# Two-layer transformer trunk with mixed attention heads and routed expert feed-forward

A Trainium2 kernel in raw Bass, and a series of changes to it. Each change is traced through the code, then its result is given.

The kernel carries 256 tokens of width 1024 through two layers, each with normalisation, 16 attention heads, an output projection, and a router followed by gated experts. Every engine runs its own instruction stream: the tensor engine fills eight PSUM banks, the vector and scalar engines do the arithmetic and empty the banks, and queues on the sync engine load weights into a six-slot ring. The class `Banks` plans each use of a bank outside the expert lots ahead of time and orders it with a full and a free semaphore per bank. The attention loops are software pipelines over heads, ordered by counts such as `max_ready`, `exp_ready` and `p_ready`. Experts run in lots of four inside device loops, with extra rounds when some expert holds more than 32 tokens.

## The inputs

The reference program's inputs, by name, type and shape:

~~~text
x: float32 [1, 256, 1024]
norm_mix: float32 [2, 1024]
norm_ffn: float32 [2, 1024]
norm_final: float32 [1024]
rel_bias_table: float32 [32, 8]
w_in_even: float32 [1, 1024, 1184]
g_mla_q: float32 [1, 256]
g_mla_kv: float32 [1, 128]
w_mla_qb: float32 [1, 256, 768]
w_mla_kvb: float32 [1, 128, 1024]
swa_sinks: float32 [1, 8]
w_out_even: float32 [1, 1024, 1024]
w_in_odd: float32 [1, 1024, 3072]
w_out_odd: float32 [1, 1024, 1024]
moe_w_group: float32 [2, 1024, 4]
moe_b_group: float32 [2, 4]
moe_w_router: float32 [2, 1024, 32]
moe_b_router: float32 [2, 32]
moe_w_gate: float32 [2, 32, 1024, 256]
moe_w_up: float32 [2, 32, 1024, 256]
moe_w_down: float32 [2, 32, 256, 1024]
~~~

## The kernel

This version passes the check below. Parts that the changes do not touch are left out, as marked.

~~~python
from contextlib import ExitStack
import numpy as np
import concourse.bass as bass
from concourse import mybir
F32 = mybir.dt.float32
I32 = mybir.dt.int32
ALU = mybir.AluOpType
ACT = mybir.ActivationFunctionType
AX = mybir.AxisListType
P = 128
T = 256
TT = T // P
D = 1024
KD = D // P
HALF = D // 2
HEADS = 8
HD = 64
DEPTH = 2
EPS = 1e-6
NEG = -1e30
MLA_QR, MLA_KVR, ROPE = 256, 128, 32
MLA_SCALE = float(HD + ROPE) ** -0.5
HEAD_SCALE = float(HD) ** -0.5
WINDOW = 128
BUCKETS, MAX_DIST = 32, 2048
GROUPS, PER_GROUP = 4, 8
EXPERTS = GROUPS * PER_GROUP
NR = GROUPS + EXPERTS
FE = 256
SLOTS = 32
LOT = P // SLOTS
LOTS = EXPERTS // LOT
ROUNDS = T // SLOTS
BUILDS = LOTS + 1
RING = 6
SLOT_COLS = KD * HALF
BLK = T + P
def shape_constants():
# ... lines 39 to 51 left out
    freqs = (np.float32(10000.0) ** (-np.arange(0, ROPE, 2, dtype=np.float32) / np.float32(ROPE))).astype(np.float32)
    ang = np.arange(T, dtype=np.float32)[None, :] * freqs[:, None]
    cos, sin = np.cos(ang).astype(np.float32), np.sin(ang).astype(np.float32)
    one = np.ones((HD, T), np.float32)
    parts["qrope"] = np.concatenate([one, cos, cos, sin, -sin])
    parts["kcos"] = np.concatenate([one, cos, cos, cos, cos])
    parts["ksin"] = np.concatenate([one, -sin, sin, sin, -sin])
    k2, k1 = t[None, :], q[None, :]
    parts["causal"] = np.concatenate([np.where(k2 <= p + P, 0.0, NEG), np.where(k1 <= p, 0.0, NEG)], 1)
    parts["strict"] = np.concatenate([np.where(k2 < p + P, 0.0, NEG), np.where(k1 < p, 0.0, NEG)], 1)
    carry = np.ones((P, BLK))
    carry[:, [T - 1, BLK - 1]] = 0.0
    parts["carry"] = carry
    at, n = {}, 0
    for name, a in parts.items():
        at[name] = (n, n + a.shape[1])
        n += a.shape[1]
    return np.ascontiguousarray(np.concatenate([np.asarray(a, np.float32) for a in parts.values()], 1)), at
def distance_constants():
    dist = T - 1 - np.arange(BLK)
    n = np.maximum(dist, 0)
    exact = BUCKETS // 2
# ... lines 74 to 82 left out
PAR = {}
# ... lines 84 to 88 left out
PAR_COLS = _n
class Banks:
    def __init__(self, nc, ctx):
        self.t = [ctx.enter_context(nc.psum_tensor(f"bank{i}", [P, 512], F32)) for i in range(8)]
        self.full = [ctx.enter_context(nc.semaphore(f"bank{i}_full")) for i in range(8)]
        self.free = [ctx.enter_context(nc.semaphore(f"bank{i}_free")) for i in range(8)]
        self.uses = [0] * 8
        self.at = {}
    def plan(self, key, bank):
        self.at[key] = (bank, self.uses[bank])
        self.uses[bank] += 1
    def begin(self, pe, key):
        b, n = self.at[key]
        if n:
            pe.wait_ge(self.free[b], n)
        return self.t[b]
    def written(self, ins, key):
        ins.then_inc(self.full[self.at[key][0]], 1)
    def read(self, eng, key):
        b, n = self.at[key]
        eng.wait_ge(self.full[b], n + 1)
        return self.t[b]
    def taken(self, eng, key):
        b, n = self.at[key]
        eng.wait_ge(self.free[b], n + 1)
    def release(self, ins, key):
        ins.then_inc(self.free[self.at[key][0]], 1)
class Steps:
    def __init__(self, sem):
        self.sem, self.n = sem, 0
    def __call__(self, eng, ins):
        self.n += 1
        ins.then_inc(self.sem, 1)
        eng.wait_ge(self.sem, self.n)
def trunk(nc, x, stream, kvb, router_w, params, table, consts, onehot, masks, w_gate, w_up, w_down, out, at):
    ctx = ExitStack()
    with ctx:
        def sb(name, shape, dt=F32):
            return ctx.enter_context(nc.sbuf_tensor(name, shape, dt))
        sems = {}
        def sem(name):
            if name not in sems:
                sems[name] = ctx.enter_context(nc.semaphore(name))
            return sems[name]
        B = Banks(nc, ctx)
        bank = B.t
        bias_rows = nc.dram_tensor("bias_rows", [2, HEADS, P * (BLK + 1)], F32, kind="Internal").ap()
# ... lines 136 to 168 left out
        hT = sb("hT", [P, 2, P])
        def view(tile, a, shape):
            flat = tile[:, :, :].rearrange("p a b -> p (a b)")[:, a:a + int(np.prod(shape))]
            names = " ".join("abc"[:len(shape)])
            sizes = dict(zip("abc"[1:], shape[1:]))
            return flat.rearrange(f"p ({names}) -> p {names}", **sizes) if len(shape) > 1 else flat
        junk = view(kT, 0, [D])
        oT = view(u, 0, [KD, T])
        low, lowsq = sc[:, :, 0:T], pr[:, :, 0:T]
        lowr, krt = cs[:, :, 0:T], pt[:, :, 0:T]
        rt = view(v1, 0, [16, TT, EXPERTS])
        sel = view(v2, 0, [TT, P])
        wsel = view(v2, TT * P, [TT * 2, P])
        wT = view(v2, 3 * TT * P, [T])
        xg = view(bias, 0, [KD, P])
        part = view(bias, D, [2, 512])
        ys = view(bias, 2 * D, [2, HALF])
        def c(name, rows_=slice(0, P)):
            return con[rows_, at[name][0]:at[name][1]]
        def pcol(name, k=None):
            a, b = PAR[name]
            return par[:, a:b] if k is None else par[:, a + k:a + k + 1]
        ident, ones = c("ident"), c("ones")
        def win(s):
            return ring[:, s, :].rearrange("p (k n) -> p k n", k=KD)
        B.plan("rows", 7)
        upto = []
        for l in range(DEPTH):
# ... lines 197 to 215 left out
            for n in range(2 * HEADS):
                B.plan(("s", l, n), n % 3)
                B.plan(("t", l, n), 3 + n % 2)
                if n % 2 == 0:
                    B.plan(("o", l, n // 2), 5 + (n // 2) % 3)
            for i in range(4):
                B.plan(("out", l, i), i)
            for b in range(4):
                B.plan(("uT", l, "ffn", b), 4 + b)
            B.plan(("route parts", l), 1)
            B.plan(("route", l), 0)
            B.plan(("rank", l), 2)
            upto.append(list(B.uses))
        moe1 = [2 + LOTS] * 4 + [3 + LOTS] * 2
        moe0 = [1] * RING
        land = {("in", 0): [0] * RING, ("moe", 0): [16] * RING,
                ("in", 1): [16 + 32 * LOTS] * RING, ("out", 1): [32 + 32 * LOTS] * RING,
                ("moe", 1): [32 + 32 * LOTS] * 4 + [48 + 32 * LOTS] * 2}
        def arrived(eng, phase, s):
            eng.wait_ge(sem(f"slot{s}_landed"), land[phase][s] + 16)
# ... lines 236 to 259 left out
        PLACING = 3
        AWAY = -65536.0
        def h_complete(eng, i):
            if i == 0:
                eng.wait_ge(sem("x_loaded"), 16 * TT)
            elif i % 2:
                for b in range(4):
                    B.taken(eng, ("out", i // 2, b))
            else:
                eng.wait_ge(sem(f"moe_added{i // 2 - 1}"), 1)
        def pv_done(eng, l, n):
            if n % 2 == 0:
                eng.wait_ge(sem(f"pv_even{l}"), n // 2 + 1)
            else:
                B.read(eng, ("o", l, n // 2))
        def swa_head(n):
            return (n - HEADS) // 2 + 4 * (n % 2)
        def in1_reads(eng, e, which):
            dst = ([qT[:, 2 * i:2 * i + 2, :] for i in (0, 1)] + [kT[:, 2 * i:2 * i + 2, :] for i in (0, 1)]
                   + [v1[:, i, :] for i in range(TT)]
                   + [qT[:, 4 + 2 * i:6 + 2 * i, :] for i in (0, 1)] + [kT[:, 4 + 2 * i:6 + 2 * i, :] for i in (0, 1)]
                   + [v2[:, i, :] for i in range(TT)])
            for i in range(12):
                if i % 2 == which:
                    src = B.read(eng, ("in1", i))
                    o = dst[i]
                    s = src[:, :] if i in (4, 5, 10, 11) else src[:, :].rearrange("p (c t) -> p c t", c=2)
                    if which:
                        ins = e.activation(o, s, ACT.Copy)
                    else:
                        ins = e.tensor_copy(o, s)
                    B.release(ins, ("in1", i))
        def act_lot(act, q, it):
            for e in range(LOT):
                act.wait_ge(q.freed[e], q.free_base[e] + 1 + it)
                if e >= 2:
                    act.wait_ge(q.summed, it * LOT + (e - 1))
                nc.scalar.activation(part[:, e % 2, :], bank[e % 2][:, :], ACT.Copy).then_inc(q.part_ready, 1)
            act.wait_ge(q.summed, it * LOT + LOT)
            nc.scalar.activation(sil[:, :, :], bank[2][:, 0:2 * P].rearrange("p (j s) -> p j s", j=2),
                                 ACT.Silu).then_inc(q.silu_ready, 1)
            act.wait_ge(q.y_done, it + 1)
            nc.scalar.activation(ys[:, 0, :], bank[4][:, :], ACT.Copy).then_inc(q.y0_ready, 1)
        def route(dve, V, l, step):
            NG = GROUPS
            def wide(a, n):
                return a.unsqueeze(2).broadcast_to([P, TT, n])
            src = B.read(dve, ("route parts", l))
            V.tensor_copy(part[0:NR, 0, 0:T], src[0:NR, 0:T]).then_inc(sem("logits0_ready"), 1)
            src = B.read(dve, ("route", l))
            dve.sem_inc(B.free[B.at[("route parts", l)][0]], 1)
            rb = pcol(f"rbias{l}").unsqueeze(1).broadcast_to([P, TT, NR])
            ins = V.tensor_tensor(lg[:, :, :], src[:, 0:TT * HD].rearrange("p (t n) -> p t n", t=TT)[:, :, 0:NR],
                                  rb, ALU.add)
            B.release(ins, ("route", l))
            B.taken(dve, ("route", l))
            G, E = lg[:, :, 0:NG], lg[:, :, NG:]
            best = rt[:, 0, :, 0:8]
            def col(i):
                return best[:, :, i]
            step(dve, V.tensor_reduce(col(0), G, AX.X, ALU.max))
            V.tensor_tensor(rt[:, 1, :, 0:NG], G, wide(col(0), NG), ALU.subtract).then_inc(sem(f"glog_ready{l}"), 1)
            def first_max(x_, top, order, n_, tmp, mark):
                for tt in range(TT):
                    ins = V.scalar_tensor_tensor(out=tmp[:, tt, :], in0=x_[:, tt, :], scalar=best[:, tt, top:top + 1],
                                                 in1=order, op0=ALU.is_equal, op1=ALU.mult)
                step(dve, ins)
                step(dve, V.tensor_reduce(col(1), tmp, AX.X, ALU.max))
                step(dve, V.tensor_tensor(mark, tmp, wide(col(1), n_), ALU.is_equal))
# ... lines 329 to 338 left out
            first_max(rt[:, 4, :, :], 3, c("first32"), EXPERTS, rt[:, 5, :, :], rt[:, 7, :, :])
            V.tensor_tensor(mem[:, :, :], rt[:, 6, :, :], rt[:, 7, :, :], ALU.add).then_inc(sem("members"), 1)
            V.tensor_tensor(st[:, 10:12], col(3), col(2), ALU.subtract).then_inc(sem(f"gap_ready{l}"), 1)
            def marked(dst, i, values):
                for tt in range(TT):
                    ins = V.tensor_tensor_reduce(rt[:, 8 + i, tt, :], rt[:, 6 + i, tt, :], values(tt), 1.0, 0.0,
                                                 ALU.mult, ALU.add, dst[:, tt, i:i + 1])
                return ins
# ... lines 347 to 362 left out
        def count_rounds(dve, V, l, step):
            step(dve, V.tensor_scalar(rt[:, 10, 0, 0:ROUNDS - 1], c("limits"), st[:, 14:15], None, ALU.is_lt))
            step(dve, V.tensor_reduce(st[:, 15:16], rt[:, 10, 0, 0:ROUNDS - 1], AX.X, ALU.add))
            V.tensor_scalar(nrounds[:, :], st[:, 15:16], 1.0, None, ALU.add).then_inc(sem(f"rounds_known{l}"), 1)
        def placing(V, later):
            over, pos, under = rt[:, 11, :, 0:2], rt[:, 12, :, 0:2], rt[:, 13, :, 0:2]
            V.tensor_scalar(over, rank[:, :, :], float(SLOTS), AWAY, ALU.is_ge, ALU.mult)
            ins = V.tensor_tensor(pos, base[:, :, :], rank[:, :, :], ALU.add)
            if later:
                yield V.tensor_scalar(under, rank[:, :, :], 0.0, AWAY, ALU.is_lt, ALU.mult)
                yield V.tensor_tensor(over, over, under, ALU.add)
            else:
                yield ins
            yield V.tensor_tensor(cur[:, :, :], pos, over, ALU.add)
        def place(dve, V, step):
            for ins in placing(V, False):
                step(dve, ins)
        def next_round(dve, V, l, r):
            s = sem(f"round_step{l}")
            n = (r - 1) * (PLACING + 1)
            V.tensor_scalar(rank[:, :, :], rank[:, :, :], float(SLOTS), None, ALU.subtract).then_inc(s, 1)
            dve.wait_ge(s, n + 1)
            for k, ins in enumerate(placing(V, True)):
                ins.then_inc(s, 1)
                dve.wait_ge(s, n + k + 2)
        def pick(dve, V, q, n):
# ... lines 389 to 396 left out
            for tt in range(TT):
                for i in range(2):
                    ins = V.tensor_scalar(wsel[:, 2 * tt + i, :], c("iota"), cur[:, tt, i:i + 1],
                                          gate[:, tt, i:i + 1], ALU.is_equal, ALU.mult)
            ins.then_inc(q.wsel_built, 1)
            dve.wait_ge(q.wsel_built, n + 1)
            V.tensor_scalar(cur[:, :, :], cur[:, :, :], float(P), None, ALU.subtract).then_inc(q.sel_step, 1)
            dve.wait_ge(q.sel_step, n * 2 + 2)
            V.memset(st[:, 9:10], 0.0)
        def dve_lot(dve, V, q, it, n):
            l = q.l
            gain = par[:, PAR[f"gffn{l}"][0]:PAR[f"gffn{l}"][1]]
            for hf in range(2):
                dve.wait_ge(q.gathered, it * 2 + (hf + 1))
                ks = slice(4 * hf, 4 * hf + 4)
                V.tensor_tensor(xg[:, ks, :], bank[(3, 2)[hf]][:, :].rearrange("p (k s) -> p k s", k=4),
                                gain[:, ks].unsqueeze(2).broadcast_to([P, 4, P]), ALU.mult).then_inc(q.x_ready, 1)
            dve.wait_ge(q.w_turned, it + 1)
            V.tensor_copy(wT[:, :], bank[4][:, 0:T]).then_inc(q.w_ready, 1)
            pick(dve, V, q, n)
            dve.wait_ge(q.silu_ready, it + 1)
            V.tensor_tensor(hT[:, :, :], sil[:, :, :], bank[2][:, 2 * P:4 * P].rearrange("p (j s) -> p j s", j=2),
                            ALU.mult).then_inc(q.h_ready, 1)
            dve.wait_ge(q.freed[RING - 1], q.free_base[RING - 1] + 1 + it)
            V.tensor_copy(ys[:, 1, :], bank[5][:, :]).then_inc(q.y1_ready, 1)
            for hf in range(2):
                for tt in range(TT):
                    dve.wait_ge(q.combined, it * 4 + (2 * hf + tt + 1))
                    dst = h[:, tt, hf * HALF:(hf + 1) * HALF]
                    V.tensor_tensor(dst, dst, bank[6 + tt][:, :], ALU.add).then_inc(q.added, 1)
        def pe_lot(pe, q, it, n):
            def mm(o, lhsT, rhs, start, stop, **kw):
                return nc.tensor.matmul(o, lhsT, rhs, start=start, stop=stop, **kw)
            pe.wait_ge(q.sel_built, n + 1)
# ... lines 431 to 441 left out
            def total(e):
                pe.wait_ge(q.part_ready, it * LOT + (e + 1))
                for j in range(4):
                    ins = mm(bank[2][:, j * P + e * SLOTS:j * P + (e + 1) * SLOTS],
                             part[:, e % 2, j * P:(j + 1) * P], c("stack"), True, True)
                ins.then_inc(q.summed, 1)
# ... lines 448 to 487 left out
            def up_loads(q, it, g):
                for e in range(LOT):
                    sp.wait_ge(q.freed[e], q.free_base[e] + it)
                    half = ring[:, e, :].rearrange("p (w n) -> p w n", w=2)
                    for w, src in enumerate((w_gate, w_up)):
                        one = src[q.l, bass.ds(g * LOT + e, 1)].rearrange("e (p k) f -> p (e k f)", k=KD)
                        sp.dma_start(half[:, w, :], one).then_inc(q.landed[e], 16)
            def down_loads(q, it, g):
                for pair in range(LOT // 2):
                    s = LOT + pair
                    sp.wait_ge(q.freed[s], q.free_base[s] + it)
                    half = ring[:, s, :].rearrange("p (e j n) -> p e j n", e=2, j=2)
                    for e in range(2):
                        one = w_down[q.l, bass.ds(g * LOT + 2 * pair + e, 1)]
                        sp.dma_start(half[:, e], one.rearrange("e (j p) d -> p (e j) d", p=P))\
                          .then_inc(q.landed[s], 16)
            def expert_loads(q, it, g):
                up_loads(q, it, g)
                down_loads(q, it, g)
            def more_rounds(l):
                sp.wait_ge(sem(f"rounds_known{l}"), 1)
                r_end = sp.value_load(nrounds[0:1, 0:1], min_val=1, max_val=ROUNDS)
                with sp.If(r_end > 1):
                    for s in range(RING):
                        sp.wait_ge(main[l].freed[s], main[l].free_base[s] + LOTS * (l + 1))
                    with sp.Fori(1, r_end) as r:
                        with sp.Fori(0, LOTS) as g:
                            expert_loads(more[l], (r - 1) * LOTS + g, g)
                    sp.wait_ge(sem(f"moe_added{l}"), 1)
                with sp.Else():
                    sp.nop()
# ... lines 519 to 550 left out
        def _(pool):
# ... lines 552 to 558 left out
            def spread(w):
                for seg, (a, n) in enumerate(((0, T), (T, P))):
                    src_ap = bass.AP(bias_rows.tensor, w * HEADS * P * (BLK + 1) + P - 1 + seg * P,
                                     [[BLK, P], [P * (BLK + 1), HEADS], [1, n]])
                    pool.dma_start(bias[:, :, a:a + n], src_ap).then_inc(sem("bias_ready"), 16)
            spread(0)
            pool.wait_ge(sem("kr_parts"), 1)
            B.taken(pool, ("low", 3))
            src = [krt[HD:P, i, :].unsqueeze(1).broadcast_to([HD, HEADS, T]) for i in range(2)]
            nc.gpsimd.tensor_tensor(kT[HD:P, :, :], src[0], src[1], ALU.add).then_inc(sem("kr_ready"), 1)
            pool.wait_ge(sem("moe_added0"), 1)
            spread(1)
        @block.scalar
        def _(act):
# ... lines 573 to 575 left out
            act.dma_start(msk[:, :, :], masks).then_inc(sem("tab_loaded"), 16)
            act.dma_start(rw[:, :, :, :], router_w).then_inc(sem("par_loaded"), 16)
            def norm_half(i):
                act.wait_ge(sem("eps_ready"), 1)
                nc.scalar.activation(st[:, 6:7], st[:, 8:9], ACT.Sqrt)
                h_complete(act, i)
                act.wait_ge(sem("h_read"), i)
                nc.scalar.activation(junk[:, :], h[:, 0, :], ACT.Square,
                                     accum_out=st[:, 0:1]).then_inc(sem("ss_act"), 1)
                act.wait_ge(sem("ss_act"), i + 1)
                act.wait_ge(sem("ss_dve"), i + 1)
                nc.scalar.activation(st[:, 2:4], st[:, 0:2], ACT.Sqrt, bias=st[:, 8:9],
                                     scale=1.0 / D).then_inc(sem("std_ready"), 1)
            def normed_tile0(i):
                act.wait_ge(sem("rstd_ready"), i + 1)
                nc.scalar.activation(u[:, 0, :], h[:, 0, :], ACT.Copy, scale=st[:, 4:5])\
                  .then_inc(sem("u0_ready"), 1)
            def uT_banks(l, which):
                for b in (0, 2):
                    src = B.read(act, ("uT", l, which, b))
                    for j in range(2):
                        k = 2 * b + j
                        ins = nc.scalar.activation(uT[:, k, :], src[:, j * T:(j + 1) * T], ACT.Copy,
                                                   scale=pcol(f"g{which}{l}", k))
                    B.release(ins, ("uT", l, which, b))
            for l in range(DEPTH):
# ... lines 602 to 607 left out
                if l == 0:
# ... lines 609 to 618 left out
                    for i in range(4):
                        src = B.read(act, ("mk", i))
                        ins = nc.scalar.activation(kT[0:HD, 2 * i:2 * i + 2, :],
                                                   src[0:HD, :].rearrange("p (c t) -> p c t", c=2), ACT.Copy)
                        B.release(ins, ("mk", i))
                else:
                    in1_reads(act, nc.scalar, 1)
                for i in range(2 * HEADS + 2):
                    if i < 2 * HEADS:
                        j = i % 3
                        if l == 0 or i < HEADS:
                            act.wait_ge(sem(f"max_ready{l}"), i + 1)
                            if i >= 3:
                                B.read(act, ("t", l, i - 3))
                            nc.scalar.activation(pr[:, j, 0:T], sc[:, j, 0:T], ACT.Exp, bias=nm[:, j, 0:1],
                                                 accum_out=nm[:, j, 2:3])
                            ins = nc.scalar.activation(pr[:, j, T:BLK], sc[:, j, T:BLK], ACT.Exp,
                                                       bias=nm[:, j, 1:2], accum_out=nm[:, j, 3:4])
                            if l == 0 and i >= HEADS:
                                hh = swa_head(i)
                                ins = nc.scalar.activation(nm[:, j, 4:6], nm[:, j, 0:2], ACT.Exp,
                                                           bias=pcol("sinks", hh))
                            ins.then_inc(sem(f"exp_ready{l}"), 1)
                        else:
                            m = i - HEADS
                            B.taken(act, ("s", l, i))
                            B.read(act, ("t", l, i - 3))
                            step(act, nc.scalar.activation(pr[:, j, :], sc[:, j, :], ACT.Abs))
                            step(act, nc.scalar.activation(pr[:, j, :], pr[:, j, :], ACT.Exp, scale=-1.0))
                            nc.scalar.activation(pr[:, j, :], pr[:, j, :], ACT.Ln, bias=1.0)\
                              .then_inc(sem("ln_ready"), 1)
                    if l == 1 and HEADS <= i - 1 < 2 * HEADS:
                        n = i - 1
                        act.wait_ge(sem("tail_ready"), n - HEADS + 1)
                        nc.scalar.activation(pr[:, n % 3, :], sc[:, n % 3, :], ACT.Exp)\
                          .then_inc(sem("sb_ready"), 1)
                    if i >= 2:
                        n = i - 2
                        src = B.read(act, ("t", l, n))
                        if n >= 2:
                            pv_done(act, l, n - 2)
                        ins = nc.scalar.activation(pt[:, n % 2, :], src[:, 0:BLK], ACT.Copy)
                        B.release(ins, ("t", l, n))
                norm_half(2 * l + 1)
                normed_tile0(2 * l + 1)
                uT_banks(l, "ffn")
                src = B.read(act, ("route parts", l))
                nc.scalar.activation(part[0:NR, 0, T:2 * T], src[HD:HD + NR, 0:T], ACT.Copy)\
                  .then_inc(sem("logits1_ready"), 1)
                act.wait_ge(sem(f"glog_ready{l}"), 1)
                nc.scalar.activation(rt[:, 1, :, 0:GROUPS], rt[:, 1, :, 0:GROUPS], ACT.Exp)\
                  .then_inc(sem(f"gexp_ready{l}"), 1)
                act.wait_ge(sem(f"gap_ready{l}"), 1)
                nc.scalar.activation(st[:, 12:14], st[:, 10:12], ACT.Exp).then_inc(sem(f"gapexp_ready{l}"), 1)
                with act.Fori(0, LOTS) as g:
                    act_lot(act, main[l], LOTS * l + g)
# ... lines 675 to 684 left out
        def _(dve):
            step = Steps(sem("dve_step"))
            V = nc.vector
            step(dve, V.memset(st[:, 8:9], EPS))
            V.memset(st[:, 9:10], 0.0).then_inc(sem("eps_ready"), 1)
            def bias_over_distances():
                dve.wait_ge(sem("con_loaded"), 16)
                dve.wait_ge(sem("par_loaded"), 32)
                dve.wait_ge(sem("tab_loaded"), 48)
                step(dve, V.tensor_scalar(nsink[:, :], pcol("sinks"), -1.0, None, ALU.mult))
                src = B.read(dve, "rows")
                for w in range(2):
                    ins = V.tensor_tensor(rows[:, w, :], src[0:HEADS, 0:BLK], msk[:, w, :], ALU.add)
                    if w == 0:
                        ins.then_inc(sem("rows_step"), 1)
                B.release(ins, "rows")
            def roots(i):
                h_complete(dve, i)
                V.tensor_tensor_reduce(u[:, 1, :], h[:, 1, :], h[:, 1, :], 1.0, 0.0, ALU.mult, ALU.add,
                                       st[:, 1:2]).then_inc(sem("ss_dve"), 1)
                dve.wait_ge(sem("std_ready"), i + 1)
                V.reciprocal(st[:, 4:6], st[:, 2:4]).then_inc(sem("rstd_ready"), 1)
                dve.wait_ge(sem("rstd_ready"), i + 1)
                dve.wait_ge(sem("ss_dve"), i + 1)
            def norm_turn(i, l, which):
                roots(i)
                V.tensor_scalar(u[:, 1, :], h[:, 1, :], st[:, 5:6], None, ALU.mult).then_inc(sem("u1_ready"), 1)
                if i == 0:
                    bias_over_distances()
# ... lines 714 to 723 left out
            for l in range(DEPTH):
# ... lines 725 to 762 left out
                for i in range(2 * HEADS + 6):
                    if i < 2 * HEADS:
                        j = i % 3
                        src = B.read(dve, ("s", l, i))
                        if i >= 3 and (l == 0 or i - 3 < HEADS):
                            dve.wait_ge(sem(f"exp_ready{l}"), i - 2)
                        elif i >= 3:
                            dve.wait_ge(sem("sb_ready"), i - 2 - HEADS)
                        if l == 0 and i < HEADS:
                            scale, add = MLA_SCALE, c("causal")
                        elif l == 0:
                            scale, add = HEAD_SCALE, bias[:, swa_head(i), :]
                            dve.wait_ge(sem("bias_ready"), 32)
                        elif i < HEADS:
                            scale, add = HEAD_SCALE, bias[:, i, :]
                            dve.wait_ge(sem("bias_ready"), 64)
                        else:
                            scale, add = HEAD_SCALE, c("strict")
                        ins = V.scalar_tensor_tensor(out=sc[:, j, :], in0=src[:, 0:BLK], scalar=scale, in1=add,
                                                     op0=ALU.mult, op1=ALU.add)
                        B.release(ins, ("s", l, i))
                        if l == 0 or i < HEADS:
                            B.taken(dve, ("s", l, i))
                            V.tensor_reduce(nm[:, j, 0:1], sc[:, j, 0:T], AX.X, ALU.max, negate=True)
                            ins = V.tensor_reduce(nm[:, j, 1:2], sc[:, j, T:BLK], AX.X, ALU.max, negate=True)
                            if l == 0 and i >= HEADS:
                                step(dve, ins)
                                hh = swa_head(i)
                                ins = V.tensor_scalar(nm[:, j, 0:2], nm[:, j, 0:2], nsink[:, hh:hh + 1], None, ALU.min)
                            ins.then_inc(sem(f"max_ready{l}"), 1)
                    n = i - 1
                    if 0 <= n < 2 * HEADS:
                        j = n % 3
                        if l == 1 and n >= HEADS:
                            m = n - HEADS
                            dve.wait_ge(sem("ln_ready"), m + 1)
                            step(dve, V.scalar_tensor_tensor(out=cs[:, 0, :], in0=sc[:, j, :], scalar=0.0,
                                                             in1=pr[:, j, :], op0=ALU.max, op1=ALU.add))
                            step(dve, V.tensor_tensor_scan(cs[:, 1, ::-1], c("carry")[:, ::-1], cs[:, 0, ::-1], 0.0,
                                                           ALU.mult, ALU.add))
                            V.tensor_tensor(sc[:, j, :], sc[:, j, :], cs[:, 1, :], ALU.subtract)\
                             .then_inc(sem("tail_ready"), 1)
                        else:
                            dve.wait_ge(sem(f"exp_ready{l}"), n + 1)
                            if l == 0 and n >= HEADS:
                                step(dve, V.tensor_tensor(nm[:, j, 2:4], nm[:, j, 2:4], nm[:, j, 4:6], ALU.add))
                            step(dve, V.reciprocal(nm[:, j, 6:8], nm[:, j, 2:4]))
                            V.tensor_scalar(pr[:, j, 0:T], pr[:, j, 0:T], nm[:, j, 6:7], None, ALU.mult)\
                             .then_inc(sem(f"p_ready{l}"), 1)
                            V.tensor_scalar(pr[:, j, T:BLK], pr[:, j, T:BLK], nm[:, j, 7:8], None, ALU.mult)\
                             .then_inc(sem(f"p_ready{l}"), 1)
                    n = i - 4
                    if n >= 1 and n % 2 == 1 and n < 2 * HEADS:
                        src = B.read(dve, ("o", l, n // 2))
                        ins = V.tensor_copy(oT[:, n // 2, :], src[:, 0:T])
                        B.release(ins, ("o", l, n // 2))
                for i in range(4):
                    src = B.read(dve, ("out", l, i))
                    tt, hf = i // 2, i % 2
                    dst = h[:, tt, hf * HALF:(hf + 1) * HALF]
# ... lines 823 to 833 left out
                with dve.If(r_end > 1):
                    with dve.Fori(1, r_end) as r:
# ... lines 836 to 839 left out
                        dve.wait_ge(more[l].added, r * (LOTS * 4))
                    V.memset(st[:, 9:10], 0.0).then_inc(sem(f"moe_added{l}"), 1)
                with dve.Else():
                    dve.wait_ge(main[l].added, LOTS * (l + 1) * 4)
                    V.memset(st[:, 9:10], 0.0).then_inc(sem(f"moe_added{l}"), 1)
            roots(2 * DEPTH)
            dve.wait_ge(sem("gfinal_loaded"), 16)
# ... lines 847 to 851 left out
        def _(pe):
            spent = []
            def carry(ins):
                if spent:
                    ins.then_inc(sem(f"slot{spent.pop()}_freed"), 1)
                return ins
            def mm(o, lhsT, rhs, start, stop, **kw):
                return carry(nc.tensor.matmul(o, lhsT, rhs, start=start, stop=stop, **kw))
            pe.wait_ge(sem("tab_loaded"), 48)
            o = B.begin(pe, "rows")
            B.written(mm(o[0:HEADS, 0:BLK], tab[:, :], hot[:, :], True, True), "rows")
            def turn_u(i, l, which):
                for tt in range(TT):
                    pe.wait_ge(sem(f"u{tt}_ready"), i + 1)
                    if i == 0 and tt == 0:
                        pe.wait_ge(sem("con_loaded"), 16)
                    for b in range(4):
                        o = B.begin(pe, ("uT", l, which, b)) if tt == 0 else bank[B.at[("uT", l, which, b)][0]]
                        for j in range(2):
                            src = u[:, tt, :].rearrange("p (d k) -> p k d", k=KD)[:, 2 * b + j, :]
                            ins = carry(nc.tensor.transpose(o[:, j * T + tt * P:j * T + (tt + 1) * P], src, ident))
                        if tt == TT - 1:
                            B.written(ins, ("uT", l, which, b))
            def turned(l, which, k):
                if k % 2 == 0:
                    B.taken(pe, ("uT", l, which, k // 2))
            def featured(o, w, cols, M, p0=0, first=None):
                for k in range(KD):
                    if first is not None:
                        turned(first, "mix", k)
                    ins = mm(o[p0:p0 + M, :], w[:, k, cols:cols + M], uT[:, k, :], k == 0, k == KD - 1)
                return ins
            def tokened(o, w, tt, cols, n):
                for k in range(KD):
                    ins = mm(o, uT[:, k, tt * P:(tt + 1) * P], w[:, k, cols:cols + n], k == 0, k == KD - 1)
                return ins
            def slot_freed(s):
                spent.append(s)
            for l in range(DEPTH):
# ... lines 891 to 970 left out
                def operands(n):
                    if l == 0 and n < HEADS:
                        return qT[:, n, :], kT[:, n, :]
                    p0 = HD * (n % 2)
                    if l == 0:
                        return swq[p0:p0 + HD, (n - HEADS) // 2, :], swk[p0:p0 + HD, :]
                    return qT[p0:p0 + HD, n // 2, :], kT[p0:p0 + HD, n // 2, :]
                def values(n, tt):
                    if l == 0 and n >= HEADS:
                        return v2[:, tt, HD * (n % 2):HD * (n % 2) + HD]
                    return (v1 if n < HEADS else v2)[:, tt, (n % HEADS) * HD:(n % HEADS + 1) * HD]
                for i in range(2 * HEADS + 3):
                    if i < 2 * HEADS:
                        q_, k_ = operands(i)
                        o = B.begin(pe, ("s", l, i))
                        mm(o[:, 0:T], q_[:, P:T], k_, True, True)
                        B.written(mm(o[:, T:BLK], q_[:, 0:P], k_[:, 0:P], True, True), ("s", l, i))
                    n = i - 2
                    if 0 <= n < 2 * HEADS:
                        j = n % 3
                        if l == 0 or n < HEADS:
                            pe.wait_ge(sem(f"p_ready{l}"), 2 * n + 2)
                        else:
                            pe.wait_ge(sem("sb_ready"), n - HEADS + 1)
                        o = B.begin(pe, ("t", l, n))
                        nc.tensor.transpose(o[:, 0:P], pr[:, j, T:BLK], ident)
                        nc.tensor.transpose(o[:, P:2 * P], pr[:, j, 0:P], ident)
                        ins = nc.tensor.transpose(o[:, 2 * P:3 * P], pr[:, j, P:2 * P], ident)
                        B.written(ins, ("t", l, n))
                    n = i - 3
                    if n >= 0:
                        B.taken(pe, ("t", l, n))
                        p0 = HD * (n % 2)
                        o = B.begin(pe, ("o", l, n // 2)) if n % 2 == 0 else bank[B.at[("o", l, n // 2)][0]]
                        mm(o[p0:p0 + HD, 0:T], values(n, 0), pt[:, n % 2, 0:T], True, True)
                        ins = mm(o[p0:p0 + HD, P:T], values(n, 1), pt[:, n % 2, T:BLK], False, True,
                                 skip_group_check=True)
                        if n % 2 == 0:
# ... lines 1009 to 1013 left out
                for i in range(4):
                    tt, hf = i // 2, i % 2
                    s = LOT + hf
                    if tt == 0:
                        arrived(pe, ("in", 0) if l == 0 else ("out", 1), s)
                    o = B.begin(pe, ("out", l, i))
                    for k in range(KD):
                        ins = mm(o[:, :], oT[:, k, tt * P:(tt + 1) * P], win(s)[:, k, :], k == 0, k == KD - 1)
                    B.written(ins, ("out", l, i))
                    if tt == 1:
                        slot_freed(s)
                turn_u(2 * l + 1, l, "ffn")
                o = B.begin(pe, ("route parts", l))
                for k in range(KD):
                    turned(l, "ffn", k)
                    p0 = HD * (k % 2)
                    ins = mm(o[p0:p0 + NR, 0:T], rw[:, l, k, :], uT[:, k, :], k < 2, k >= KD - 2)
                B.written(ins, ("route parts", l))
                o = B.begin(pe, ("route", l))
                pe.wait_ge(sem("logits0_ready"), l + 1)
                pe.wait_ge(sem("logits1_ready"), l + 1)
                for tt in range(TT):
                    for which in range(2):
                        ins = mm(o[:, tt * HD:tt * HD + NR], part[0:NR, 0, which * T + tt * P:which * T + (tt + 1) * P],
                                 ident[0:NR, 0:NR], which == 0, which == 1)
                B.written(ins, ("route", l))
                pe.wait_ge(sem("members"), l + 1)
                o = B.begin(pe, ("rank", l))
                both = mem[:, :, :].rearrange("p t e -> p (t e)")
                mm(o[:, 0:2 * EXPERTS], c("earlier"), both, True, False)
                mm(o[:, EXPERTS:2 * EXPERTS], ones, mem[:, 0, :], False, True)
                mm(o[:, 2 * EXPERTS:3 * EXPERTS], ones, mem[:, 0, :], True, False)
                ins = mm(o[:, 2 * EXPERTS:3 * EXPERTS], ones, mem[:, 1, :], False, True)
                B.written(ins, ("rank", l))
                for b in range(8):
                    pe.wait_ge(B.free[b], upto[l][b])
                with pe.Fori(0, LOTS) as g:
                    pe_lot(pe, main[l], LOTS * l + g, BUILDS * l + g)
# ... lines 1052 to 1063 left out
def _stream(inp):
    def cols(w, parts):
        return np.ascontiguousarray(np.concatenate([w[:, a:b] for a, b in parts], 1)).reshape(P, -1)
    w0 = inp["w_in_even"][0]
# ... lines 1068 to 1087 left out
def kernel(**inputs):
# ... lines 1089 to 1095 left out
    def put(name, v):
        par[:, PAR[name][0]:PAR[name][1]] = v
# ... lines 1098 to 1115 left out
    args = [nc.dram_tensor(k, v.shape, mybir.dt.from_np(v.dtype), kind="ExternalInput").ap() for k, v in arrays.items()]
    out = nc.dram_tensor("out", (1, T, D), F32, kind="ExternalOutput").ap()
# ... lines 1118 to 1121 left out
~~~

## The check

Each version is built for the chip and then run in the instruction-level simulator with its race detector on. The run must end, and the outputs must be finite and agree with the reference within bounds. A version can fail by a data race (a PSUM bank conflict among them), a semaphore race, a deadlock, NaN or inf, wrong values, a read of memory that it has not written, or a refusal by the build. The simulator fills memory that was never written with NaN and refuses most reads of bytes that still belong to an earlier tile.

## Change 1, to the kernel above

~~~diff
--- before.py
+++ after.py
@@ -222,8 +222,8 @@
                 B.plan(("out", l, i), i)
             for b in range(4):
                 B.plan(("uT", l, "ffn", b), 4 + b)
-            B.plan(("route parts", l), 1)
-            B.plan(("route", l), 0)
+            for tt in range(TT):
+                B.plan(("route", l, tt), tt)
             B.plan(("rank", l), 2)
             upto.append(list(B.uses))
         moe1 = [2 + LOTS] * 4 + [3 + LOTS] * 2
@@ -304,15 +304,11 @@
             NG = GROUPS
             def wide(a, n):
                 return a.unsqueeze(2).broadcast_to([P, TT, n])
-            src = B.read(dve, ("route parts", l))
-            V.tensor_copy(part[0:NR, 0, 0:T], src[0:NR, 0:T]).then_inc(sem("logits0_ready"), 1)
-            src = B.read(dve, ("route", l))
-            dve.sem_inc(B.free[B.at[("route parts", l)][0]], 1)
-            rb = pcol(f"rbias{l}").unsqueeze(1).broadcast_to([P, TT, NR])
-            ins = V.tensor_tensor(lg[:, :, :], src[:, 0:TT * HD].rearrange("p (t n) -> p t n", t=TT)[:, :, 0:NR],
-                                  rb, ALU.add)
-            B.release(ins, ("route", l))
-            B.taken(dve, ("route", l))
+            for tt in range(TT):
+                src = B.read(dve, ("route", l, tt))
+                ins = V.tensor_tensor(lg[:, tt, :], src[:, 0:NG + EXPERTS], pcol(f"rbias{l}"), ALU.add)
+                B.release(ins, ("route", l, tt))
+            B.taken(dve, ("route", l, TT - 1))
             G, E = lg[:, :, 0:NG], lg[:, :, NG:]
             best = rt[:, 0, :, 0:8]
             def col(i):
@@ -402,7 +398,6 @@
             dve.wait_ge(q.wsel_built, n + 1)
             V.tensor_scalar(cur[:, :, :], cur[:, :, :], float(P), None, ALU.subtract).then_inc(q.sel_step, 1)
             dve.wait_ge(q.sel_step, n * 2 + 2)
-            V.memset(st[:, 9:10], 0.0)
         def dve_lot(dve, V, q, it, n):
             l = q.l
             gain = par[:, PAR[f"gffn{l}"][0]:PAR[f"gffn{l}"][1]]
@@ -662,9 +657,6 @@
                 norm_half(2 * l + 1)
                 normed_tile0(2 * l + 1)
                 uT_banks(l, "ffn")
-                src = B.read(act, ("route parts", l))
-                nc.scalar.activation(part[0:NR, 0, T:2 * T], src[HD:HD + NR, 0:T], ACT.Copy)\
-                  .then_inc(sem("logits1_ready"), 1)
                 act.wait_ge(sem(f"glog_ready{l}"), 1)
                 nc.scalar.activation(rt[:, 1, :, 0:GROUPS], rt[:, 1, :, 0:GROUPS], ACT.Exp)\
                   .then_inc(sem(f"gexp_ready{l}"), 1)
@@ -1023,25 +1015,19 @@
                     if tt == 1:
                         slot_freed(s)
                 turn_u(2 * l + 1, l, "ffn")
-                o = B.begin(pe, ("route parts", l))
+                outs = [B.begin(pe, ("route", l, tt)) for tt in range(TT)]
                 for k in range(KD):
                     turned(l, "ffn", k)
-                    p0 = HD * (k % 2)
-                    ins = mm(o[p0:p0 + NR, 0:T], rw[:, l, k, :], uT[:, k, :], k < 2, k >= KD - 2)
-                B.written(ins, ("route parts", l))
-                o = B.begin(pe, ("route", l))
-                pe.wait_ge(sem("logits0_ready"), l + 1)
-                pe.wait_ge(sem("logits1_ready"), l + 1)
-                for tt in range(TT):
-                    for which in range(2):
-                        ins = mm(o[:, tt * HD:tt * HD + NR], part[0:NR, 0, which * T + tt * P:which * T + (tt + 1) * P],
-                                 ident[0:NR, 0:NR], which == 0, which == 1)
-                B.written(ins, ("route", l))
+                    for tt in range(TT):
+                        ins = mm(outs[tt][:, 0:GROUPS + EXPERTS], uT[:, k, tt * P:(tt + 1) * P], rw[:, l, k, :],
+                                 k == 0, k == KD - 1)
+                        if k == KD - 1:
+                            B.written(ins, ("route", l, tt))
                 pe.wait_ge(sem("members"), l + 1)
                 o = B.begin(pe, ("rank", l))
-                both = mem[:, :, :].rearrange("p t e -> p (t e)")
-                mm(o[:, 0:2 * EXPERTS], c("earlier"), both, True, False)
-                mm(o[:, EXPERTS:2 * EXPERTS], ones, mem[:, 0, :], False, True)
+                mm(o[:, 0:EXPERTS], c("earlier"), mem[:, 0, :], True, True)
+                mm(o[:, EXPERTS:2 * EXPERTS], ones, mem[:, 0, :], True, False)
+                mm(o[:, EXPERTS:2 * EXPERTS], c("earlier"), mem[:, 1, :], False, True)
                 mm(o[:, 2 * EXPERTS:3 * EXPERTS], ones, mem[:, 0, :], True, False)
                 ins = mm(o[:, 2 * EXPERTS:3 * EXPERTS], ones, mem[:, 1, :], False, True)
                 B.written(ins, ("rank", l))
~~~

The change computes the router logits token-major straight into one bank per token tile, adds `rbias` per tile, and drops the logit copies, the `st[:, 9:10]` memset in `pick` and the merged `rank` matmul. Two things are to be checked: whether both tiles of `lg` are complete when `tensor_reduce` reads them, and whether nothing in `pick` or after it relies on the `st[:, 9:10]` memset.

`B.plan(("route", l, tt), tt)` puts tile 0 in bank 0 and tile 1 in bank 1, and `B.written` marks each at its eighth product, `k == KD - 1`. A start clears bits of its own bank only, so the interleaved sums stay whole. `route` adds into `lg[:, 0, :]`, then `lg[:, 1, :]`, and `B.taken(dve, ("route", l, TT - 1))` waits for the second add. The first add is ahead of that vector instruction in the engine's strict FIFO queue, so the wait for the second add's increment covers it too. Both tiles are complete, and each bank gets one release for one planned use.

The dropped memset wrote 0.0 and carried no `.then_inc`. The memset that raises `eps_ready` already put 0.0 in `st[:, 9:10]`, so value and counts stay. `cur` keeps `dve.wait_ge(q.sel_step, n * 2 + 2)`.

In `rank`, columns 32 to 63 take `ones` on tile 0 and then `earlier` on tile 1, adjacent and under one start: the removed lines' two terms.

Verdict: it passes the check.

Result: the version passed the check.

## Change 2, to the kernel above

~~~diff
--- before.py
+++ after.py
@@ -1039,9 +1039,9 @@
                 B.written(ins, ("route", l))
                 pe.wait_ge(sem("members"), l + 1)
                 o = B.begin(pe, ("rank", l))
-                both = mem[:, :, :].rearrange("p t e -> p (t e)")
-                mm(o[:, 0:2 * EXPERTS], c("earlier"), both, True, False)
-                mm(o[:, EXPERTS:2 * EXPERTS], ones, mem[:, 0, :], False, True)
+                mm(o[:, 0:EXPERTS], c("earlier"), mem[:, 0, :], True, True)
+                mm(o[:, EXPERTS:2 * EXPERTS], ones, mem[:, 0, :], True, False)
+                mm(o[:, EXPERTS:2 * EXPERTS], c("earlier"), mem[:, 1, :], False, True)
                 mm(o[:, 2 * EXPERTS:3 * EXPERTS], ones, mem[:, 0, :], True, False)
                 ins = mm(o[:, 2 * EXPERTS:3 * EXPERTS], ones, mem[:, 1, :], False, True)
                 B.written(ins, ("rank", l))
~~~

The change replaces the one `rank` matmul over both token tiles with one `earlier` matmul per tile, and issues the `ones` matmul for the second tile first. Two things are to be checked: whether the finished counts in `o[:, 0:EXPERTS]` survive the later matmuls that start in the same bank, and whether `o[:, EXPERTS:2 * EXPERTS]` ends as the sum of its two products.

`("rank", l)` lies in bank 2, and the first matmul writes columns 0 to 31 of it with start and stop. Two later starts follow in the same bank, at column 32 and at column 64. The Trainium skill, page "PSUM — Partial Sum Buffer", says that such a start clears the written bits of the whole 2 KiB bank but not its data. None of the four later matmuls addresses columns 0 to 31, so no one acts on the cleared bits there, and the counts survive.

Columns 32 to 63 first take `ones` on `mem[:, 0, :]` with start, which overwrites and sets their bits. The next matmul is `earlier` on `mem[:, 1, :]` with start False, and no start lies between the two, so it adds. The result is tile 0's total plus tile 1's earlier members, the two products of the removed lines.

The start at column 64 comes after that sum is finished. Matmuls complete in program order, so the one `B.written` on the fifth covers all five, and `members` still precedes every read of `mem`.

Verdict: it passes the check.

Result: the version passed the check.

## Change 3, to the kernel above

~~~diff
--- before.py
+++ after.py
@@ -59,9 +59,9 @@
     k2, k1 = t[None, :], q[None, :]
     parts["causal"] = np.concatenate([np.where(k2 <= p + P, 0.0, NEG), np.where(k1 <= p, 0.0, NEG)], 1)
     parts["strict"] = np.concatenate([np.where(k2 < p + P, 0.0, NEG), np.where(k1 < p, 0.0, NEG)], 1)
-    carry = np.ones((P, BLK))
-    carry[:, [T - 1, BLK - 1]] = 0.0
-    parts["carry"] = carry
+    restart = np.zeros((P, BLK))
+    restart[:, [T - 1, BLK - 1]] = 1.0
+    parts["restart"] = restart
     at, n = {}, 0
     for name, a in parts.items():
         at[name] = (n, n + a.shape[1])
@@ -183,6 +183,7 @@
         xg = view(bias, 0, [KD, P])
         part = view(bias, D, [2, 512])
         ys = view(bias, 2 * D, [2, HALF])
+        after = view(cs, 0, [BLK + 1])
         def c(name, rows_=slice(0, P)):
             return con[rows_, at[name][0]:at[name][1]]
         def pcol(name, k=None):
@@ -272,6 +273,8 @@
                 eng.wait_ge(sem(f"pv_even{l}"), n // 2 + 1)
             else:
                 B.read(eng, ("o", l, n // 2))
+        def is_sb(l, n):
+            return l == 1 and n >= HEADS
         def swa_head(n):
             return (n - HEADS) // 2 + 4 * (n % 2)
         def in1_reads(eng, e, which):
@@ -626,7 +629,7 @@
                 for i in range(2 * HEADS + 2):
                     if i < 2 * HEADS:
                         j = i % 3
-                        if l == 0 or i < HEADS:
+                        if not is_sb(l, i):
                             act.wait_ge(sem(f"max_ready{l}"), i + 1)
                             if i >= 3:
                                 B.read(act, ("t", l, i - 3))
@@ -781,7 +784,7 @@
                         ins = V.scalar_tensor_tensor(out=sc[:, j, :], in0=src[:, 0:BLK], scalar=scale, in1=add,
                                                      op0=ALU.mult, op1=ALU.add)
                         B.release(ins, ("s", l, i))
-                        if l == 0 or i < HEADS:
+                        if not is_sb(l, i):
                             B.taken(dve, ("s", l, i))
                             V.tensor_reduce(nm[:, j, 0:1], sc[:, j, 0:T], AX.X, ALU.max, negate=True)
                             ins = V.tensor_reduce(nm[:, j, 1:2], sc[:, j, T:BLK], AX.X, ALU.max, negate=True)
@@ -791,26 +794,27 @@
                                 ins = V.tensor_scalar(nm[:, j, 0:2], nm[:, j, 0:2], nsink[:, hh:hh + 1], None, ALU.min)
                             ins.then_inc(sem(f"max_ready{l}"), 1)
                     n = i - 1
-                    if 0 <= n < 2 * HEADS:
+                    if is_sb(l, n) and n < 2 * HEADS:
                         j = n % 3
-                        if l == 1 and n >= HEADS:
-                            m = n - HEADS
-                            dve.wait_ge(sem("ln_ready"), m + 1)
-                            step(dve, V.scalar_tensor_tensor(out=cs[:, 0, :], in0=sc[:, j, :], scalar=0.0,
-                                                             in1=pr[:, j, :], op0=ALU.max, op1=ALU.add))
-                            step(dve, V.tensor_tensor_scan(cs[:, 1, ::-1], c("carry")[:, ::-1], cs[:, 0, ::-1], 0.0,
-                                                           ALU.mult, ALU.add))
-                            V.tensor_tensor(sc[:, j, :], sc[:, j, :], cs[:, 1, :], ALU.subtract)\
-                             .then_inc(sem("tail_ready"), 1)
-                        else:
-                            dve.wait_ge(sem(f"exp_ready{l}"), n + 1)
-                            if l == 0 and n >= HEADS:
-                                step(dve, V.tensor_tensor(nm[:, j, 2:4], nm[:, j, 2:4], nm[:, j, 4:6], ALU.add))
-                            step(dve, V.reciprocal(nm[:, j, 6:8], nm[:, j, 2:4]))
-                            V.tensor_scalar(pr[:, j, 0:T], pr[:, j, 0:T], nm[:, j, 6:7], None, ALU.mult)\
-                             .then_inc(sem(f"p_ready{l}"), 1)
-                            V.tensor_scalar(pr[:, j, T:BLK], pr[:, j, T:BLK], nm[:, j, 7:8], None, ALU.mult)\
-                             .then_inc(sem(f"p_ready{l}"), 1)
+                        if n == HEADS:
+                            step(dve, V.memset(after[:, BLK:BLK + 1], 1.0))
+                        dve.wait_ge(sem("left_ready"), n - HEADS + 1)
+                        if n > HEADS:
+                            dve.wait_ge(sem("sb_ready"), n - HEADS)
+                        step(dve, V.tensor_tensor_scan(after[:, 0:BLK][:, ::-1], pr[:, j, ::-1],
+                                                       c("restart")[:, ::-1], 1.0, ALU.mult, ALU.max))
+                        dve.wait_ge(sem("share_ready"), n - HEADS + 1)
+                        V.tensor_tensor(pr[:, j, :], sc[:, j, :], after[:, 1:BLK + 1], ALU.mult)\
+                         .then_inc(sem("sb_ready"), 1)
+                    elif 0 <= n < 2 * HEADS:
+                        j = n % 3
+                        dve.wait_ge(sem(f"exp_ready{l}"), n + 1)
+                        if l == 0 and n >= HEADS:
+                            step(dve, V.tensor_tensor(nm[:, j, 2:4], nm[:, j, 2:4], nm[:, j, 4:6], ALU.add))
+                        step(dve, V.reciprocal(nm[:, j, 6:8], nm[:, j, 2:4]))
+                        V.tensor_scalar(pr[:, j, 0:T], pr[:, j, 0:T], nm[:, j, 6:7], None, ALU.mult)
+                        V.tensor_scalar(pr[:, j, T:BLK], pr[:, j, T:BLK], nm[:, j, 7:8], None, ALU.mult)\
+                         .then_inc(sem(f"p_ready{l}"), 1)
                     n = i - 4
                     if n >= 1 and n % 2 == 1 and n < 2 * HEADS:
                         src = B.read(dve, ("o", l, n // 2))
@@ -987,15 +991,15 @@
                         B.written(mm(o[:, T:BLK], q_[:, 0:P], k_[:, 0:P], True, True), ("s", l, i))
                     n = i - 2
                     if 0 <= n < 2 * HEADS:
-                        j = n % 3
-                        if l == 0 or n < HEADS:
-                            pe.wait_ge(sem(f"p_ready{l}"), 2 * n + 2)
+                        if is_sb(l, n):
+                            pe.wait_ge(sem("sb_ready"), n - HEADS + 1)
                         else:
-                            pe.wait_ge(sem("sb_ready"), n - HEADS + 1)
+                            pe.wait_ge(sem(f"p_ready{l}"), n + 1)
+                        w = pr[:, n % 3, :]
                         o = B.begin(pe, ("t", l, n))
-                        nc.tensor.transpose(o[:, 0:P], pr[:, j, T:BLK], ident)
-                        nc.tensor.transpose(o[:, P:2 * P], pr[:, j, 0:P], ident)
-                        ins = nc.tensor.transpose(o[:, 2 * P:3 * P], pr[:, j, P:2 * P], ident)
+                        nc.tensor.transpose(o[:, 0:P], w[:, T:BLK], ident)
+                        nc.tensor.transpose(o[:, P:2 * P], w[:, 0:P], ident)
+                        ins = nc.tensor.transpose(o[:, 2 * P:3 * P], w[:, P:2 * P], ident)
                         B.written(ins, ("t", l, n))
                     n = i - 3
                     if n >= 0:
~~~

The change rewrites the vector engine's layer-1 later-head step as a multiplicative scan over `restart` into `after`, waiting on `left_ready` and `share_ready`, and makes `p_ready` count once per head. Two things are to be checked: whether `p_ready` at `n + 1` means both parts of `pr[:, j, :]` are scaled, and whether `left_ready` and `share_ready` are raised for every head that waits on them.

The two scalings of `pr[:, j, :]` are issued one after the other on the vector engine's strict FIFO queue, and only the second carries `.then_inc(sem(f"p_ready{l}"), 1)`. That is one increment per head, 16 in layer 0 and 8 in layer 1, and the tensor engine now asks for `n + 1`. Counts and waits agree, so this place holds.

The diff brings in `left_ready` and `share_ready` with a `dve.wait_ge` each and no increment. The scalar engine's layer-1 branch for heads 8 to 15 still runs `Abs`, `Exp` and `Ln` and raises `ln_ready`. At `i` = 9 the vector engine reaches head 8 and waits for `left_ready` at 1, which stays 0.

At its own `i` = 9 the scalar engine waits for `tail_ready` at 1, but the subtraction that raised it is deleted. The tensor engine at head 8 waits for `sb_ready` at 1. One raiser stands behind `left_ready`, the other, the old scalar `Exp`, behind `tail_ready`; that doubled raise is a second fault, never reached. All three engines stay parked.

Verdict: it deadlocks.

Result: the version deadlocked.

~~~text
DeadlockException: Deadlock detected!
simulate(): machine quiescent with 7 timeline(s) still parked — deadlock:
  The program has branches, so an instruction said to be still to come may never run.
  Core 0: DVE is stuck at I-1757 (TensorScalarPtr, kernel.py:804): left_ready (Sem251) is 0 and must be >= 1. Nothing found on this core adds to it.
  Core 0: ACT is stuck at I-791 (Activation, kernel.py:656): tail_ready (Sem236) is 0 and must be >= 1. Nothing found on this core adds to it.
  Core 0: PE is stuck at I-3281 (EventSemaphore, just before kernel.py:1000): sb_ready (Sem237) is 0 and must be >= 1. ACT I-791 (Activation, kernel.py:656) would add 1, but ACT is stuck at it; 15 more instructions would add to it.
[cut]
~~~
